# A change to a kernel

A Trainium2 kernel in raw Bass. Each change is traced through the code before it is run; then its result is given, and at the end why.

## The inputs

From the reference program:

~~~python
D_MODEL = 1024
BATCH = 1
SEQ = 1024
DEPTH = 1
DEC_BATCH = 1
DEC_SEQ = 64
PAST_LEN = 512
CHUNK = 64
D_MIX = D_MODEL
POOL_WINDOWS = (2, 4, 8, 16)
POOL_GROUPS = len(POOL_WINDOWS)
POOL_WIDTH = D_MIX // 2
POOL_GROUP_DIM = POOL_WIDTH // POOL_GROUPS
POOL_HIST = max(POOL_WINDOWS) - 1
SB_WIDTH = D_MIX - POOL_WIDTH
SB_HEAD_DIM = 64
SB_HEADS = SB_WIDTH // SB_HEAD_DIM
QBLOCK = 128
N_GROUPS = 4
EXPERTS_PER_GROUP = 4
N_EXPERTS = N_GROUPS * EXPERTS_PER_GROUP
TOP_K = 2
D_EXPERT = D_MODEL // 4
ALPHA = (2 * DEPTH) ** 0.25
BETA = (8 * DEPTH) ** -0.25
LN_EPS = 1e-5
kernel_name = "hybrid_pool_stickbreak_hmoe_stream_step"
_drawn_inputs = setup_inputs
def setup_inputs(seed: int = 0) -> dict:
    key = jax.random.key(seed)
    ks = jax.random.split(key, 24)
    def nrm(k, shape, scale=1.0):
        return jax.random.normal(k, shape, jnp.float32) * scale
    d = D_MODEL
    col_scale = jnp.concatenate([
        jnp.full((POOL_WIDTH,), BETA, jnp.float32),
        jnp.ones((2 * SB_WIDTH,), jnp.float32),
        jnp.full((SB_WIDTH,), BETA, jnp.float32)])
    return {
        'x_prompt': nrm(ks[0], (BATCH, SEQ, d)),
        'x_sample': nrm(ks[1], (DEC_BATCH, DEC_SEQ, d)),
        'c_prompt': nrm(ks[2], (BATCH, d)),
        'c_sample': nrm(ks[3], (DEC_BATCH, d)),
        'cache_k': nrm(ks[4], (DEPTH, DEC_BATCH, PAST_LEN, SB_HEADS, SB_HEAD_DIM)),
        'cache_v': nrm(ks[5], (DEPTH, DEC_BATCH, PAST_LEN, SB_HEADS, SB_HEAD_DIM), BETA),
        'state_pool': nrm(ks[6], (DEPTH, DEC_BATCH, POOL_HIST, POOL_WIDTH), BETA),
        'w_mod': nrm(ks[7], (DEPTH, d, 6 * d), 0.1 * d ** -0.5),
        'b_mod': nrm(ks[8], (DEPTH, 6 * d), 0.02),
        'w_in': nrm(ks[9], (DEPTH, d, POOL_WIDTH + 3 * SB_WIDTH), d ** -0.5) * col_scale,
        'w_pool': nrm(ks[10], (DEPTH, POOL_GROUPS, POOL_GROUP_DIM, POOL_GROUP_DIM), POOL_GROUP_DIM ** -0.5),
        'pool_scale': 1.0 + nrm(ks[11], (DEPTH, POOL_WIDTH), 0.1),
        'w_out': nrm(ks[12], (DEPTH, D_MIX, d), BETA * D_MIX ** -0.5),
        'ln1_g': 1.0 + nrm(ks[13], (DEPTH, d), 0.05),
        'ln1_b': nrm(ks[14], (DEPTH, d), 0.02),
        'ln2_g': 1.0 + nrm(ks[15], (DEPTH, d), 0.05),
        'ln2_b': nrm(ks[16], (DEPTH, d), 0.02),
        'w_group': nrm(ks[17], (DEPTH, d, N_GROUPS), d ** -0.5),
        'b_group': nrm(ks[18], (DEPTH, N_GROUPS), 0.01),
        'w_router': nrm(ks[19], (DEPTH, d, N_EXPERTS), d ** -0.5),
        'b_router': nrm(ks[20], (DEPTH, N_EXPERTS), 0.01),
        'w_up': nrm(ks[21], (DEPTH, N_EXPERTS, d, 2 * D_EXPERT), d ** -0.5),
        'w_down': nrm(ks[22], (DEPTH, N_EXPERTS, D_EXPERT, d), BETA * D_EXPERT ** -0.5),
    }
def setup_inputs(seed=0):
    import zlib
    import numpy as np
    out = dict(_drawn_inputs(seed))
    spreads = {}
    factors = {'cache_k': 5.884,
     'cache_v': 2.904,
     'state_pool': 3.453,
     'ln2_b': 2.859,
     'b_group': 6.268,
     'b_router': 26.479}
    for name, (base, spread) in spreads.items():
        noise = np.random.default_rng([zlib.crc32(name.encode()), seed]).standard_normal(out[name].shape)
        drawn = base * np.exp(spread * noise) if base else spread * noise
        out[name] = __import__('jax').numpy.asarray(drawn.astype(out[name].dtype))
    for name, factor in factors.items():
        out[name] = (out[name] * factor).astype(out[name].dtype)
    return out
~~~

## The kernel

This version passes the check below. Parts that the changes do not touch are left out, as marked.

~~~python
from contextlib import ExitStack, contextmanager
import concourse.bass as bass
from concourse import mybir
ALU = mybir.AluOpType
ACT = mybir.ActivationFunctionType
AX_X = mybir.AxisListType.X
F32 = mybir.dt.float32
F32R = mybir.dt.float32r
BF16 = mybir.dt.bfloat16
I32 = mybir.dt.int32
P = 128
D = 1024
KC = D // P
SEQ, DEC = 1024, 64
NT = SEQ + DEC
PT = SEQ // P
TILES = PT + 1
# ... lines 18 to 20 left out
NMOD = 6 * D
# ... lines 22 to 24 left out
EPS = 1e-5
ALPHA = 2.0 ** 0.25
# ... lines 27 to 29 left out
NG, EPG, NE = 4, 4, 16
DE = 256
SLOT_TILES = (2 * NT - NE) // P + NE
SLOT_TILES_MIN = -(-2 * NT // P)
# ... lines 34 to 36 left out
def rows(i):
    return P if i < PT else DEC
# ... lines 39 to 50 left out
        self.sem, self.n, self.turns = sem, 0, 0
# ... lines 52 to 59 left out
def turns(eng, count, per):
    before = {t: t.n for t in per}
# ... lines 62 to 69 left out
def build(nc, x_prompt, x_sample, c_prompt, c_sample, cache_k, cache_v, state_pool,
# ... lines 71 to 75 left out
    mod_d = dram("mod_d", [2, NMOD])
    x1_d = dram("x1_d", [NT, D])
    hn2_d = dram("hn2_d", [NT + P, D])
    ff_d = dram("ff_d", [NT + P, D])
    with ExitStack() as outer:
# ... lines 81 to 83 left out
        psum = outer.enter_context(nc.psum_tensor("psum", [P, 8, 512], F32))
        logits = osb("logits", [P, TILES, NLOG])
        mhalf = osb("mhalf", [P, 16])
# ... lines 87 to 97 left out
def block_a(nc, ident, mhalf, psum, proj, utail, mod_d, x_prompt, x_sample, c_prompt, c_sample,
            w_mod, b_mod, w_in, state_pool):
    with ExitStack() as ctx:
        def sb(name, shape, dt=F32):
            return ctx.enter_context(nc.sbuf_tensor(name, shape, dt))
        def sem(name):
            return ctx.enter_context(nc.semaphore(name))
# ... lines 105 to 375 left out
    for order, i in enumerate((PT,) + tuple(range(PT))):
# ... lines 377 to 398 left out
    order = {"S": 0, "N": 1, "M0": 2, "M1": 3, "P": 4, "T0": 5, "T1": 6, "R": 7}
    for u in at:
        at[u].sort(key=lambda x: order[x[0]])
    over = [x for u in sorted(at) if u > UNITS for x in at.pop(u)]
# ... lines 403 to 407 left out
def block_b(nc, ident, mhalf, psum, proj, utail, logits, mod_d, x1_d, hn2_d, x_prompt, x_sample,
# ... lines 409 to 412 left out
    with ExitStack() as ctx:
        def sb(name, shape, dt=F32):
            return ctx.enter_context(nc.sbuf_tensor(name, shape, dt))
        def sem(name):
            return ctx.enter_context(nc.semaphore(name))
# ... lines 418 to 430 left out
        psc, ve, rs = small[:, 0:4], small[:, 4:6], small[:, 6:8]
# ... lines 432 to 463 left out
        wo_hi_ready, wo_split, mix_hi_ready, mix_lo_ready = map(sem, ("wo_hi_ready", "wo_split", "mix_hi_ready", "mix_lo_ready"))
        b_const0, b_const = map(sem, ("b_const0", "b_const"))
        kv_turned, k_copied, v_copied = map(sem, ("kv_turned", "k_copied", "v_copied"))
        k_stored = [sem("k_stored0"), sem("k_stored1")]
        out_stored = sem("out_stored")
        tail_turned, tail_copied = map(sem, ("tail_turned", "tail_copied"))
        pool_mixed, pool_copied = map(sem, ("pool_mixed", "pool_copied"))
        z_done, stay_ready, take_ready, left_ready, a_ready = map(sem, ("z_done", "stay_ready", "take_ready", "left_ready", "a_ready"))
        a_turned, aT_copied, pv_done, att_copied = map(sem, ("a_turned", "aT_copied", "pv_done", "att_copied"))
        mix_done, mix_copied = map(sem, ("mix_done", "mix_copied"))
        xb_loaded, res_ready, b_dve = map(sem, ("xb_loaded", "res_ready", "b_dve"))
        var_ready, rstd_ready = map(sem, ("var_ready", "b_rstd_ready"))
        n1_ready, x1_mid, x1_ready, n2_ready, hn2_mid, hn2_ready = map(sem, ("n1_ready", "x1_mid", "x1_ready", "n2_ready", "hn2_mid", "hn2_ready"))
        x1_stored = [sem("x1_stored0"), sem("x1_stored1")]
        hn2_stored = [sem("hn2_stored0"), sem("hn2_stored1")]
        h_turned, h_copied, logits_done, logits_copied = map(sem, ("h_turned", "h_copied", "logits_done", "logits_copied"))
# ... lines 480 to 483 left out
        zeros_ready, ff_zeroed = map(sem, ("zeros_ready", "ff_zeroed"))
# ... lines 485 to 488 left out
        def _(sp):
            sp.dma_start(kc, cache_k[0, 0].rearrange("(s p) h d -> p s (h d)", p=P)).then_inc(kc_loaded, 16)
            for t in range(TILES):
# ... lines 492 to 497 left out
                if t == 3:
# ... lines 499 to 503 left out
                    sp.dma_start(blog[:, 0:NG], b_group[0].partition_broadcast(P)).then_inc(w_loaded, 16)
                    sp.dma_start(blog[:, NG:NLOG], b_router[0].partition_broadcast(P)).then_inc(w_loaded, 16)
# ... lines 506 to 520 left out
            for j in range(TILES):
# ... lines 522 to 529 left out
                sp.dma_start(x1_d[j * P:j * P + rows(j), :].rearrange("p (k c) -> p k c", c=P), tile_of(j)).then_inc(x1_stored[j % 2], 16)
# ... lines 531 to 540 left out
        def _(pool):
# ... lines 542 to 545 left out
            pool.memset(logits[:, PT, :], 0.0).then_inc(b_const, 1)
# ... lines 547 to 556 left out
            for j in range(TILES):
                r, s = rows(j), j % 2
                pool.wait_ge(var_ready, 2 * j + 1)
                pool.tensor_tensor(rs[:, 0:1], ve[:, 0:1], mhalf[:, 0:1], ALU.pow).then_inc(rstd_ready, 1)
                x = tile_of(j)
                pool.wait_ge(n1_ready, j + 1)
                if j < LATE:
                    pool.tensor_tensor(x, x, by_chunk(l1g)[0:r], ALU.mult).then_inc(x1_mid, 1)
                    pool.wait_ge(x1_mid, j + 1)
                pool.tensor_tensor(x, x, by_chunk(l1b)[0:r], ALU.add).then_inc(x1_ready, 1)
                pool.wait_ge(var_ready, 2 * j + 2)
                pool.tensor_tensor(rs[:, 1:2], ve[:, 1:2], mhalf[:, 0:1], ALU.pow).then_inc(rstd_ready, 1)
# ... lines 569 to 573 left out
                if j < LATE:
                    pool.tensor_tensor(x, x, by_chunk(sc2)[0:r], ALU.mult).then_inc(hn2_mid, 1)
                    pool.wait_ge(hn2_mid, j + 1)
                pool.tensor_tensor(x, x, by_chunk(shift)[0:r], ALU.add).then_inc(hn2_ready, 1)
            pool.wait_ge(ff_zeroed, 48)
        @block.tensor
        def _(pe):
# ... lines 581 to 655 left out
            def mix(j, half):
                r, bank = rows(j), mix_bank(j, half)
# ... lines 658 to 668 left out
            def turn_h(j, half):
                r, bank = rows(j), turn_bank(j, half)
# ... lines 671 to 705 left out
        def _(act):
            for t in range(TILES):
# ... lines 708 to 711 left out
                act.activation(k_st[0:r, s, :], psum[0:r, 2 * s, :], ACT.Copy).then_inc(k_copied, 1)
            act.wait_ge(w_loaded, 16 * 7)
            act.wait_ge(tail_turned, 1)
            for b in range(2):
                act.activation(tail_st[:, b, :], psum[0:HIST, 4 + b, :], ACT.Copy).then_inc(tail_copied, 1)
            act.wait_ge(tail_turned, 2)
            act.activation(k_old, psum[:, 0:4, :], ACT.Copy).then_inc(tail_copied, 1)
# ... lines 719 to 731 left out
            def copy_pool(n):
                g, (t0, w) = n // 3, POOL_PIECES[n % 3]
                act.wait_ge(pool_mixed, n + 1)
                act.activation(proj[:, g, t0:t0 + w], psum[:, 7, 0:w], ACT.Copy, scale=psc[:, g:g + 1]).then_inc(pool_copied, 1)
            def copy_aT(u):
# ... lines 737 to 739 left out
                for h in range(2):
# ... lines 741 to 744 left out
                    act.activation(aT[0:m, s, h, 0:nb, 0:r], src, ACT.Copy).then_inc(aT_copied, 1)
            def mix_high(j):
# ... lines 747 to 752 left out
                act.activation(mixin[j][:, 0, :, 0:r], proj[:, 0:KC, j * P:j * P + r], ACT.Copy).then_inc(mix_hi_ready, 1)
            def copy_h(j, half):
                r = rows(j)
                act.wait_ge(h_turned, 2 * j + half + 1)
# ... lines 757 to 759 left out
                act.activation(hn2T[:, 4 * half:4 * half + 4, 0:r], src, ACT.Copy).then_inc(h_copied, 1)
# ... lines 761 to 775 left out
        def _(dve):
# ... lines 777 to 785 left out
            def weights(u):
# ... lines 787 to 798 left out
                dve.tensor_tensor(take[0:r, s, :, 0:n], take[0:r, s, :, 0:n], left[0:r, :, at + 1:at + 1 + n], ALU.mult).then_inc(a_ready, 1)
# ... lines 800 to 804 left out
            def split_wo(k):
# ... lines 806 to 810 left out
                dve.tensor_tensor(wo_lo[:, k, :], raw, wo_hi[:, k, :].bitcast(F32), ALU.subtract).then_inc(wo_split, 1)
            def mix_low(j):
                r = rows(j)
                dve.wait_ge(mix_hi_ready, j + 1)
                dve.tensor_tensor(mixin[j][:, 1, :, 0:r], proj[:, 0:KC, j * P:j * P + r], mixin[j][:, 0, :, 0:r].bitcast(F32),
                                  ALU.subtract).then_inc(mix_lo_ready, 1)
            def copy_mix(j, half):
                r = rows(j)
                dve.wait_ge(mix_done, 2 * j + half + 1)
# ... lines 820 to 824 left out
                dve.tensor_tensor(tile_of(j)[:, 4 * half:4 * half + 4, :], by_chunk(psum[0:r, mix_bank(j, half), :]), by_chunk(gate),
                                  ALU.mult).then_inc(mix_copied, 1)
            def moments(j, which):
# ... lines 828 to 832 left out
                dve.tensor_scalar(ve[0:r, which:which + 1], mv1[0:r, which, 1:2], EPS, None, ALU.add).then_inc(var_ready, 1)
            def residual(j):
# ... lines 835 to 837 left out
                dve.scalar_tensor_tensor(out=x, in0=by_chunk(xb)[0:r], scalar=ALPHA, in1=x, op0=ALU.mult, op1=ALU.add).then_inc(res_ready, 1)
# ... lines 839 to 858 left out
            def copy_logits(j):
                r = rows(j)
                dve.wait_ge(logits_done, j + 1)
                dve.tensor_tensor(logits[0:r, j, :], psum[0:r, 7, 0:NLOG], blog[0:r, :], ALU.add).then_inc(logits_copied, 1)
# ... lines 863 to 877 left out
def block_c(nc, ident, mhalf, psum, logits, mod_d, x1_d, hn2_d, ff_d, w_up, w_down, ln2_g, ln2_b,
            y_prompt, y_sample):
    with ExitStack() as ctx:
        def sb(name, shape, dt=F32):
            return ctx.enter_context(nc.sbuf_tensor(name, shape, dt))
        def sem(name):
            return ctx.enter_context(nc.semaphore(name))
# ... lines 885 to 887 left out
        TC = SLOT_TILES + 4
        UP, DN = KC * 2 * DE, 2 * D
        WE = UP + DN
        we_rows, we_hi = one_room(nc, ctx, [P, NW * WE], ("we_rows", F32), ("we_hi", F32R))
        we_raw, we_lo = one_room(nc, ctx, [P, NW * WE], ("we_raw", F32), ("we_lo", F32R))
        xg = sb("xg", [P, 2, D])
# ... lines 894 to 908 left out
        sel = [sb("sel1", [P, TILES, NE]), sb("sel2", [P, TILES, NE])]
        el = sb("el", [P, TILES, EPG])
        tmp4 = sb("tmp4", [P, TILES, EPG])
        l1, l2 = sb("l1", [P, TILES, 1]), sb("l2", [P, TILES, 1])
        best = sb("best", [P, TILES, 1])
# ... lines 914 to 922 stand in the diff
        base = sb("base", [P, NE])
        sv = sb("sv", [P, TILES, NE])
        slotf = sb("slotf", [P, TILES, 2])
# ... lines 926 to 934 left out
        ont_rows, ont = one_room(nc, ctx, [P, TILES, 2, 3, TC], ("ont_rows", F32), ("ont", F32R))
# ... lines 936 to 947 left out
        cumi = sb("cumi", [P, NE], I32)
        ntile = sb("ntile", [P, 1], I32)
        ids = sb("ids", [P, TC], I32)
        idst = sb("idst", [P, 2], I32)
        idsy = sb("idsy", [P, 2], I32)
        spare = sb("spare", [P, P])
        spare_row = sb("spare_row", [P, 1])
        tokpos = sb("tokpos", [P, TILES, 2])
        sums = sb("sums", [P, TILES])
# ... lines 957 to 963 stand in the diff
        assert room == WE
        x1_room = we_raw[:, room:room + WE]
        row_room = we_rows[:, room:room + WE]
# ... lines 967 to 974 stand in the diff
        up_loaded = [[sem(f"up_loaded{s}_{half}") for half in range(2)] for s in range(NW)]
        down_loaded = [sem(f"down_loaded{s}") for s in range(NW)]
        first_hi, wh_ready, up_ready, down_ready = map(sem, ("first_hi", "wh_ready", "up_ready", "down_ready"))
        gathered = [sem("gathered0"), sem("gathered1")]
        idst_ready, idsy_ready = map(sem, ("idst_ready", "idsy_ready"))
        minus_ready, x_turned, xh_copied, x_lowed, x_ready = map(sem, ("minus_ready", "x_turned", "xh_copied", "x_lowed", "x_ready"))
        up_done, au_copied, act_mid, act_ready = map(sem, ("up_done", "au_copied", "act_mid", "act_ready"))
        act_turned, ah_copied, at_lowed, at_ready = map(sem, ("act_turned", "ah_copied", "at_lowed", "at_ready"))
        down_done, y_copied, scattered, ff_complete = map(sem, ("down_done", "y_copied", "scattered", "ff_complete"))
# ... lines 984 to 992 stand in the diff
            return ap.broadcast_to(list(ap.shape[:-1]) + [n])
        block = ctx.enter_context(nc.Block())
        @block.sync
        def _(sp):
            def tiles_to(e):
                return sp.value_load(cumi[0:1, e:e + 1], min_val=1, max_val=SLOT_TILES + 1)
            def load(e):
                s, at = e % NW, e % NW * WE
                up = w_up[0, e].rearrange("(k p) n -> p k n", p=P)
# ... lines 1002 to 1007 left out
                for half in range(2):
                    a, b = at + half * UP // 2, at + (half + 1) * UP // 2
                    sp.dma_start(we_raw[:, a:b].rearrange("p (k n) -> p k n", k=KC // 2),
                                 up[:, half * KC // 2:(half + 1) * KC // 2, :]).then_inc(up_loaded[s][half], 16)
                if last is not None:
# ... lines 1013 to 1016 left out
            sp.wait_ge(tables_ready, 1)
            for e in range(NW, NE):
                load(e)
# ... lines 1020 to 1031 stand in the diff
            for j in range(TILES):
                dst = y_prompt[0, j * P:(j + 1) * P, :] if j < PT else y_sample[0]
                sp.wait_ge(finished, j + 1)
                sp.dma_start(dst, x1[j][0:rows(j)]).then_inc(out_stored2, 16)
            sp.wait_ge(out_stored2, 16 * TILES)
        @block.vector
        def _(dve):
            step = Tally(r_dve)
            def then(ins):
                step.inc(ins)
                dve.wait_ge(r_dve, step.n)
            G = logits[:, :, 0:NG]
            dve.wait_ge(r_const, 5)
            def pick(dst, v, top):
                then(dve.tensor_reduce(top[:, :, :].rearrange("p t a -> p (t a)"), v, AX_X, ALU.max))
                then(dve.tensor_tensor(tmp4[:, :, :], v, wide(top[:, :, :], 4), ALU.is_equal))
                then(dve.tensor_tensor(tmp4[:, :, :], tmp4[:, :, :], prio[:, None, :].broadcast_to([P, TILES, 4]), ALU.mult))
                then(dve.tensor_reduce(best[:, :, :].rearrange("p t a -> p (t a)"), tmp4[:, :, :], AX_X, ALU.max))
                then(dve.tensor_tensor(dst, tmp4[:, :, :], wide(best[:, :, :], 4), ALU.is_equal))
            pick(goh[:, :, :], G, gmax)
            dve.tensor_tensor(gsh[:, :, :], G, wide(gmax[:, :, :], NG), ALU.subtract).then_inc(r_shift, 1)
            sel4 = sel[0][:, :, :].rearrange("p t (g e) -> p t g e", g=NG)
            then(dve.tensor_tensor(sel4, logits[:, :, NG:NLOG].rearrange("p t (g e) -> p t g e", g=NG),
                                   goh[:, :, :, None].broadcast_to([P, TILES, NG, EPG]), ALU.mult))
            then(dve.tensor_reduce(el[:, :, :], sel[0][:, :, :].rearrange("p t (g e) -> p t e g", g=NG), AX_X, ALU.add))
            pick(oh[0][:, :, :], el[:, :, :], l1)
            then(dve.scalar_tensor_tensor(out=el[:, :, :], in0=oh[0][:, :, :], scalar=-3.0e38, in1=el[:, :, :],
                                          op0=ALU.mult, op1=ALU.add))
            pick(oh[1][:, :, :], el[:, :, :], l2)
            for c in range(2):
                dve.tensor_tensor(e12[c][:, :, :].rearrange("p t (g e) -> p t g e", g=NG),
                                  goh[:, :, :, None].broadcast_to([P, TILES, NG, EPG]),
                                  oh[c][:, :, None, :].broadcast_to([P, TILES, NG, EPG]), ALU.mult).then_inc(r_dve, 1)
# ... lines 1065 to 1069 left out
            dve.tensor_tensor(both[:, :, :], e12[0][:, :, :], e12[1][:, :, :], ALU.add).then_inc(r_both, 1)
# ... lines 1071 to 1106 left out
            then(dve.tensor_tensor(cmp, cum[:, None, :].broadcast_to([P, TC, NE]),
                                   tiota[:, :, None].broadcast_to([P, TC, NE]), ALU.is_le))
            then(dve.tensor_reduce(texpf[:, :], cmp, AX_X, ALU.add))
            dve.tensor_scalar(cumi[:, :], cum[:, :], 1.0, None, ALU.add)
            then(dve.tensor_scalar(texp[:, :], texpf[:, :], float(NE - 1), None, ALU.min))
            dve.wait_ge(r_counts, 2)
            dve.tensor_scalar(ids[:, :], psum[:, 6, 0:TC], spare_row[:, 0:1], None, ALU.add).then_inc(ids_ready, 1)
            then(dve.tensor_scalar(tq[:, :], texp[:, :], 11.0, None, ALU.mult))
            then(dve.tensor_scalar(tq[:, :], tq[:, :], 5, None, ALU.logical_shift_right))
            then(dve.tensor_copy(tqf[:, :], tq[:, :]))
            then(dve.scalar_tensor_tensor(out=tqf[:, :], in0=tqf[:, :], scalar=-float(NW), in1=texp[:, :], op0=ALU.mult, op1=ALU.add))
            then(dve.memset(tpack[:, 0:1], 0.0))
            then(dve.scalar_tensor_tensor(out=tpack[:, 1:TC + 1], in0=tqf[:, :], scalar=16.0, in1=texp[:, :], op0=ALU.mult, op1=ALU.add))
# ... lines 1120 to 1126 stand in the diff
                s, turn = e % NW, e // NW
                parts = ((0, UP // 2, up_loaded[s][0], up_ready), (UP // 2, UP, up_loaded[s][1], up_ready), (UP, WE, down_loaded[s], down_ready))
                for n, (lo, hi, loaded, ready) in enumerate(parts):
                    a, b = s * WE + lo, s * WE + hi
# ... lines 1131 to 1135 left out
                        dve.tensor_copy(we_hi[:, a:b], raw).then_inc(wh_ready, 1)
                        dve.wait_ge(wh_ready, (e - FIRST) * 3 + (n + 1))
                    dve.tensor_tensor(we_lo[:, a:b], raw, we_hi[:, a:b].bitcast(F32), ALU.subtract).then_inc(ready, 1)
            def add_up(j):
# ... lines 1140 to 1148 stand in the diff
                dve.wait_ge(d_sum, j + 1)
                dve.tensor_scalar(mean32[0:r, j:j + 1], sums[0:r, j:j + 1], -1.0 / (32 * D), None, ALU.mult).then_inc(d_mean, 1)
                dve.tensor_scalar(mean[0:r, j:j + 1], sums[0:r, j:j + 1], -1.0 / D, None, ALU.mult).then_inc(d_mean, 1)
            def gain(j):
# ... lines 1153 to 1161 stand in the diff
                if j >= 1:
                    gain(j - 1)
            gain(TILES - 1)
        @block.gpsimd
        def _(pool):
            pool.memset(spare[:, :], 0.0).then_inc(spare_zeroed, 1)
            pool.wait_ge(spare_zeroed, 1)
            pool.dma_start(ff_d[NT:NT + P, :].rearrange("p (k n) -> p k n", n=P),
                           spare[:, None, :].broadcast_to([P, KC, P])).then_inc(scattered, 16)
            pool.iota(spare_row[:, :], [[0, 1]], base=NT, channel_multiplier=1, allow_small_or_imprecise_dtypes=True).then_inc(r_const, 1)
            pool.iota(tiota[:, :], [[1, TC]], base=0, channel_multiplier=0, allow_small_or_imprecise_dtypes=True).then_inc(r_const, 1)
            pool.iota(ciota[:, :], [[1, P]], base=0, channel_multiplier=0, allow_small_or_imprecise_dtypes=True).then_inc(r_const, 1)
# ... lines 1174 to 1180 stand in the diff
            def fetch(t, s, turned, named):
                if turned is not None:
                    pool.wait_ge(x_turned, turned)
                pool.tensor_copy(idst[:, s:s + 1], ids[:, bass.ds(t, 1)]).then_inc(idst_ready, 1)
                pool.wait_ge(idst_ready, named)
# ... lines 1186 to 1193 stand in the diff
                pool.indirect_dma_start(ff_d, bass.IndirectOffsetOnAxis(idsy[:, s:s + 1], 0), yst[:, s, :], None,
                                        compute_op=ALU.add).then_inc(scattered, 16)
            def gate_act(t, turned):
                pool.wait_ge(au_copied, t + 1)
                pool.tensor_tensor(sg[:, :], au[:, 0:DE], sg[:, :], ALU.mult).then_inc(act_mid, 1)
                if turned is not None:
                    pool.wait_ge(act_turned, turned)
                pool.wait_ge(act_mid, t + 1)
                pool.tensor_tensor(actv[:, :], sg[:, :], au[:, DE:2 * DE], ALU.mult).then_inc(act_ready, 1)
            fetch(0, 0, None, 1)
            fetch(1, 1, None, 2)
            fetch(2, 0, 1, 3)
            fetch(3, 1, 2, 4)
# ... lines 1207 to 1232 stand in the diff
                pool.tensor_tensor(x1[j][0:r], x1[j][0:r], l2b[0:r], ALU.add).then_inc(finished, 1)
            power(0)
            for j in range(1, TILES):
# ... lines 1236 to 1239 left out
        def _(act):
            act.activation(minus[:, :], ident[:, :], ACT.Copy, scale=-1.0).then_inc(minus_ready, 1)
# ... lines 1242 to 1245 left out
            for e in range(FIRST):
                for n, (lo, hi, loaded) in enumerate(((0, UP // 2, up_loaded[e][0]), (UP // 2, UP, up_loaded[e][1]), (UP, WE, down_loaded[e]))):
                    a, b = e * WE + lo, e * WE + hi
                    act.wait_ge(loaded, 16)
                    act.activation(we_hi[:, a:b], we_raw[:, a:b], ACT.Copy).then_inc(first_hi, 1)
            def high_x(t, s):
                act.wait_ge(x_turned, t + 1)
                src = psum[:, 0:2, :].rearrange("p b (k c) -> p (b k) c", c=P)
                act.activation(x_hi[:, s, :, :], src, ACT.Copy).then_inc(xh_copied, 1)
            def low_x(t, s):
                act.wait_ge(x_lowed, t + 1)
                src = psum[:, 0:2, :].rearrange("p b (k c) -> p (b k) c", c=P)
                act.activation(x_lo[:, s, :, :], src, ACT.Copy).then_inc(x_ready, 1)
            def high_act(t):
                act.wait_ge(act_turned, t + 1)
                src = psum[:, 3, 0:2 * P].rearrange("p (k c) -> p k c", c=P)
                act.activation(at_hi[:, :, :], src, ACT.Copy).then_inc(ah_copied, 1)
            def low_act(t):
                act.wait_ge(at_lowed, t + 1)
                src = psum[:, 3, 0:2 * P].rearrange("p (k c) -> p k c", c=P)
                act.activation(at_lo[:, :, :], src, ACT.Copy).then_inc(at_ready, 1)
            def swish(t, free):
                act.wait_ge(up_done, t + 2)
                if free is not None:
                    act.wait_ge(act_ready, free)
                act.activation(sg[:, :], psum[:, 2, 0:DE], ACT.Sigmoid)
                act.activation(au[:, :], psum[:, 2, :], ACT.Copy).then_inc(au_copied, 1)
            def copy_y(t, s, free):
                gate = gslot[:, t:t + 1] if isinstance(t, int) else gslot[:, bass.ds(t, 1)]
                act.wait_ge(down_done, t + 2)
                if free is not None:
                    act.wait_ge(scattered, free)
                act.activation(yst[:, s, :], psum[:, 4:6, :].rearrange("p b n -> p (b n)"), ACT.Copy,
                               scale=gate).then_inc(y_copied, 1)
            act.wait_ge(ids_ready, 2)
            high_x(0, 0)
            low_x(0, 0)
            high_x(1, 1)
            low_x(1, 1)
            swish(0, None)
            high_x(2, 0)
            low_x(2, 0)
            high_act(0)
# ... lines 1289 to 1296 stand in the diff
                    low_x(t + 1, 1 - s)
                    high_act(t - 1)
# ... lines 1299 to 1307 stand in the diff
                act.activation(ff[j][0:r], x1[j][0:r], ACT.Square, bias=mean32[0:r, j:j + 1], scale=1.0 / 32,
                               accum_out=var[0:r, j:j + 1]).then_inc(d_var, 1)
            def normalise(j):
                r = rows(j)
                act.wait_ge(gained, j + 1)
                act.wait_ge(d_rstd, j + 1)
                act.activation(x1[j][0:r], x1[j][0:r], ACT.Copy, scale=rs[0:r, j:j + 1]).then_inc(normed, 1)
            spread(0)
            for j in range(1, TILES):
                spread(j)
                normalise(j - 1)
            normalise(TILES - 1)
        @block.tensor
        def _(pe):
# ... lines 1322 to 1328 stand in the diff
                      skip_group_check=True)
            for t in range(PT):
                n = PT - t
                mm = pe.matmul(psum[:, 6, (t + 1) * NE:TILES * NE], ones[:, :], both[:, t:t + 1, :].broadcast_to([P, n, NE]),
                               start=False, stop=(t == PT - 1), skip_group_check=True)
            mm.then_inc(r_counts, 1)
            for t in range(TILES):
                r = rows(t)
                pe.wait_ge(oneh_ready, 1)
                for c in range(2):
                    mm = pe.matmul(psum[:, 6, 0:3 * TC], onp[0:r, t, c, :], ont[0:r, t, c, :, :].rearrange("p n t -> p (n t)"), start=(t == 0 and c == 0),
                                   stop=(t == PT and c == 1))
            mm.then_inc(r_counts, 1)
            pe.wait_ge(tables_ready, 1)
            pe.wait_ge(minus_ready, 1)
            def turn_x(t, s, count, copied):
                pe.wait_ge(gathered[s], count)
                if copied is not None:
                    pe.wait_ge(x_ready, copied)
                for k in range(KC):
                    mm = pe.matmul(psum[:, k // 4, (k % 4) * P:(k % 4 + 1) * P], xg[:, s, k * P:(k + 1) * P], ident[:, :],
                                   start=(k % 4 == 0), stop=(k % 4 == 3), is_transpose=True, skip_group_check=True)
                mm.then_inc(x_turned, 1)
            def lower_x(t, s):
                pe.wait_ge(xh_copied, t + 1)
                for half in range(2):
                    mm = pe.matmul(psum[:, half, :], minus[:, :], x_hi[:, s, 4 * half:4 * half + 4, :].rearrange("p k c -> p (k c)"),
                                   start=False, stop=True, skip_group_check=True)
                mm.then_inc(x_lowed, 1)
            def turn_act(t, copied):
                pe.wait_ge(act_ready, t + 1)
                if copied is not None:
                    pe.wait_ge(at_ready, copied)
                for k in range(2):
                    mm = pe.matmul(psum[:, 3, k * P:(k + 1) * P], actv[:, k * P:(k + 1) * P], ident[:, :],
                                   start=(k == 0), stop=(k == 1), is_transpose=True, skip_group_check=True)
                mm.then_inc(act_turned, 1)
            def lower_act(t):
                pe.wait_ge(ah_copied, t + 1)
                pe.matmul(psum[:, 3, 0:2 * P], minus[:, :], at_hi[:, :, :].rearrange("p k c -> p (k c)"),
                          start=False, stop=True, skip_group_check=True).then_inc(at_lowed, 1)
            def places(t):
                both = pe.value_load(tab[0:1, bass.ds(t, 1)], min_val=0, max_val=4095)
                return [(v & 15, nc.s_assert_within(pe.snap(((v >> 4) & 3) * WE), 0, (NW - 1) * WE,
                                                    skip_runtime_bounds_check_because=MADE_SO)) for v in (both & 63, both >> 6)]
            def up(t, s, place, copied, between):
                e, at = place
                pe.wait_ge(x_ready, t + 1)
                if copied is not None:
                    pe.wait_ge(au_copied, copied)
                for k in range(KC):
                    if k % (KC // 2) == 0:
                        pe.wait_ge(up_ready, e * 2 + (1 + k // (KC // 2)))
                    for x, w in ((x_hi, we_hi), (x_hi, we_lo), (x_lo, we_hi)):
                        mm = pe.matmul(psum[:, 2, :], x[:, s, k, :], w[:, bass.ds(at + k * 2 * DE, 2 * DE)],
                                       start=(k == 0 and x is x_hi and w is we_hi), stop=(k == KC - 1 and x is x_lo))
                    if k == KC - 1:
                        mm.then_inc(up_done, 1)
                    between(k)
            def down(t, place, copied):
                e, at = place
                pe.wait_ge(at_ready, t + 1)
                pe.wait_ge(down_ready, e + 1)
                if copied is not None:
                    pe.wait_ge(y_copied, copied)
                for k in range(2):
                    for x, w in ((at_hi, we_hi), (at_hi, we_lo), (at_lo, we_hi)):
                        for half in range(2):
                            mm = pe.matmul(psum[:, 4 + half, :], x[:, k, :], w[:, bass.ds(at + (UP + k * D + half * 512), 512)],
                                           start=(k == 0 and x is at_hi and w is we_hi), stop=(k == 1 and x is at_lo))
                mm.then_inc(down_done, 1)
# ... lines 1400 to 1402 left out
            def step1(k):
                if k == 2:
                    lower_x(2, 0)
                elif k == 3:
                    turn_act(0, None)
                elif k == 5:
                    lower_act(0)
            turn_x(0, 0, 16, None)
            lower_x(0, 0)
            turn_x(1, 1, 16, 1)
            first, second = places(1)
            up(0, 0, first, None, step0)
# ... lines 1415 to 1438 stand in the diff
_OUTS = [(1, SEQ, D), (1, DEC, D), (1, 1, SEQ, HEADS, DH), (1, 1, SEQ, HEADS, DH), (1, 1, HIST, 512),
         (1, 1, DEC, HEADS, DH), (1, 1, DEC, HEADS, DH), (1, 1, HIST, 512)]
def kernel(**inputs):
# ... lines 1442 to 1455 left out
~~~

## The check

Each version is built for the chip and then run in the instruction-level simulator with its race detector on. The run must end, and the outputs must be finite and agree with the reference within bounds. A version can fail by a data race, a semaphore race, a deadlock, NaN or inf, wrong values, a read of memory that it has not written, or a refusal by the build. The simulator fills memory that was never written with NaN and refuses most reads of bytes that still belong to an earlier tile.

## Change 1, to the kernel above

~~~diff
--- before.py
+++ after.py
@@ -914,9 +914,10 @@
         gates = sb("gates", [P, TILES, 2])
         oh = [sb("oh1", [P, TILES, EPG]), sb("oh2", [P, TILES, EPG])]
         e12 = [sb("e1", [P, TILES, NE]), sb("e2", [P, TILES, NE])]
-        both = sb("both", [P, TILES, NE])
-        tri = sb("tri", [P, P])
-        ones = sb("ones", [P, P])
+        both = sb("both", [P, TILES, NE], BF16)
+        tri = sb("tri", [P, P], BF16)
+        ones = sb("ones", [P, P], BF16)
+        one_row = sb("one_row", [1, P])
         needf = sb("needf", [P, NE])
         needi = sb("needi", [P, NE], I32)
         cum = sb("cum", [P, NE])
@@ -957,7 +958,6 @@
         mean32 = sb("mean32", [P, TILES])
         mean = sb("mean", [P, TILES])
         var = sb("var", [P, TILES])
-        vare = sb("vare", [P, TILES])
         rs = sb("rs2", [P, TILES])
         last_slot = NE - 3
         room = last_slot % NW * WE
@@ -967,8 +967,12 @@
         ff_room = we_raw[:, 2 * WE:3 * WE]
         ff_more = we_rows[:, 2 * WE:3 * WE]
         x1 = [x1_room[:, n * D:(n + 1) * D] for n in range(6)] + [row_room[:, n * D:(n + 1) * D] for n in range(3, 6)]
-        g2p, l2g, l2b = [row_room[:, n * D:(n + 1) * D] for n in range(3)]
-        g2s = ont_rows[:, :, :, :, :].rearrange("p a b c d -> p (a b c d)")[:, 0:D]
+        g2p_row, l2g_row, l2b_row = [row_room[0:1, n * D:(n + 1) * D] for n in range(3)]
+        g2s_row = ont_rows[:, :, :, :, :].rearrange("p a b c d -> p (a b c d)")[0:1, 0:D]
+        l2b, g2s = xg[:, 0, :], xg[:, 1, :]
+        def pair(bank):
+            return psum[:, bank:bank + 2, :].rearrange("p b n -> p (b n)")
+        l2g, g2p, y_room = pair(0), pair(6), [pair(2), pair(4)]
         ff = [ff_room[:, n * D:(n + 1) * D] for n in range(6)] + [ff_more[:, n * D:(n + 1) * D] for n in range(3)]
         r_const, r_dve, r_exp, r_shift, r_both, r_counts = map(sem, ("r_const", "r_dve", "r_exp", "r_shift", "r_both", "r_counts"))
         oneh_ready, tables_ready, ids_ready = map(sem, ("oneh_ready", "tables_ready", "ids_ready"))
@@ -984,9 +988,9 @@
         FF_GROUPS = ((0, 1), (1, 3), (3, 6), (6, TILES))
         ff_in = [sem(f"ff_in{n}") for n in range(len(FF_GROUPS))]
         ff_group = [n for n, (lo, hi) in enumerate(FF_GROUPS) for _ in range(lo, hi)]
-        rest_in, out_stored2, spare_zeroed = map(sem, ("rest_in", "out_stored2", "spare_zeroed"))
+        rows2_in, x1_in, out_stored2, spare_zeroed = map(sem, ("rows2_in", "x1_in", "out_stored2", "spare_zeroed"))
+        row_spread, row_kept = map(sem, ("row_spread", "row_kept"))
         fetch_cleared, scatter_cleared = map(sem, ("fetch_cleared", "scatter_cleared"))
-        REST = 16 * (4 + TILES)
         scaled, d_sum, d_mean, d_var, d_vare, d_rstd, gained, normed, finished = map(
             sem, ("scaled", "d_sum", "d_mean", "d_var", "d_vare", "d_rstd", "gained", "normed", "finished"))
         def wide(ap, n):
@@ -1020,12 +1024,12 @@
             sp.wait_ge(down_ready, last_slot + 1)
             sp.wait_ge(down_done, tiles_to(last_slot))
             sp.wait_ge(r_counts, 2)
-            sp.dma_start(g2p, mod_d[0, 5 * D:6 * D].partition_broadcast(P)).then_inc(rest_in, 16)
-            sp.dma_start(g2s, mod_d[1, 5 * D:6 * D].partition_broadcast(P)).then_inc(rest_in, 16)
-            sp.dma_start(l2g, ln2_g[0].partition_broadcast(P)).then_inc(rest_in, 16)
-            sp.dma_start(l2b, ln2_b[0].partition_broadcast(P)).then_inc(rest_in, 16)
+            sp.dma_start(l2g_row, ln2_g[0:1, :]).then_inc(rows2_in, 16)
+            sp.dma_start(l2b_row, ln2_b[0:1, :]).then_inc(rows2_in, 16)
+            sp.dma_start(g2p_row, mod_d[0:1, 5 * D:6 * D]).then_inc(rows2_in, 16)
+            sp.dma_start(g2s_row, mod_d[1:2, 5 * D:6 * D]).then_inc(rows2_in, 16)
             for j in range(TILES):
-                sp.dma_start(x1[j][0:rows(j)], x1_d[j * P:j * P + rows(j), :]).then_inc(rest_in, 16)
+                sp.dma_start(x1[j][0:rows(j)], x1_d[j * P:j * P + rows(j), :]).then_inc(x1_in, 16)
             sp.wait_ge(ff_complete, 1)
             for j in range(TILES):
                 sp.dma_start(ff[j][0:rows(j)], ff_d[j * P:j * P + rows(j), :]).then_inc(ff_in[ff_group[j]], 16)
@@ -1120,7 +1124,7 @@
             then(dve.scalar_tensor_tensor(out=tab[:, :], in0=tpack[:, 1:TC + 1], scalar=64.0, in1=tpack[:, 0:TC], op0=ALU.mult, op1=ALU.add))
             then(dve.tensor_scalar(ntile[:, :], cum[:, NE - 1:NE], 1.0, None, ALU.add))
             then(dve.tensor_scalar(ntile[:, :], ntile[:, :], 1, None, ALU.logical_shift_right))
-            dve.tensor_scalar(ntile[:, :], ntile[:, :], 1, None, ALU.subtract).then_inc(tables_ready, 1)
+            dve.tensor_scalar(ntile[:, :], ntile[:, :], 2, None, ALU.subtract).then_inc(tables_ready, 1)
             then(dve.tensor_copy(gslot[:, :], psum[:, 6, TC:2 * TC]))
             dve.tensor_tensor(gslot[:, :], psum[:, 6, 2 * TC:3 * TC], gslot[:, :], ALU.add).then_inc(ids_ready, 1)
             for e in range(NE):
@@ -1140,9 +1144,10 @@
                 r = rows(j)
                 lo, hi = FF_GROUPS[ff_group[j]]
                 dve.wait_ge(ff_in[ff_group[j]], 16 * (hi - lo))
-                dve.tensor_tensor(ff[j][0:r], ff[j][0:r], (g2p if j < PT else g2s)[0:r], ALU.mult).then_inc(scaled, 1)
+                y = y_room[j % 2][0:r]
+                dve.tensor_tensor(y, ff[j][0:r], (g2p if j < PT else g2s)[0:r], ALU.mult).then_inc(scaled, 1)
                 dve.wait_ge(scaled, j + 1)
-                dve.scalar_tensor_tensor(out=x1[j][0:r], in0=x1[j][0:r], scalar=ALPHA, in1=ff[j][0:r],
+                dve.scalar_tensor_tensor(out=x1[j][0:r], in0=x1[j][0:r], scalar=ALPHA, in1=y,
                                          op0=ALU.mult, op1=ALU.add, accum_out=sums[0:r, j:j + 1]).then_inc(d_sum, 1)
             def centre(j):
                 r = rows(j)
@@ -1153,9 +1158,12 @@
                 r = rows(j)
                 dve.wait_ge(d_mean, 2 * j + 2)
                 dve.wait_ge(d_var, j + 1)
+                dve.tensor_scalar(var[0:r, j:j + 1], var[0:r, j:j + 1], EPS, None, ALU.add).then_inc(d_vare, 1)
                 dve.scalar_tensor_tensor(out=x1[j][0:r], in0=x1[j][0:r], scalar=mean[0:r, j:j + 1], in1=l2g[0:r],
                                          op0=ALU.add, op1=ALU.mult).then_inc(gained, 1)
-            dve.wait_ge(rest_in, REST)
+            dve.wait_ge(x1_in, 16 * TILES)
+            dve.wait_ge(row_spread, 4)
+            dve.wait_ge(row_kept, 2)
             for j in range(TILES):
                 add_up(j)
                 centre(j)
@@ -1174,7 +1182,8 @@
             pool.iota(tokid[:, :], [[P, TILES]], base=-NT, channel_multiplier=1, allow_small_or_imprecise_dtypes=True).then_inc(r_const, 1)
             pool.iota(prio[:, :], [[-1, 4]], base=4, channel_multiplier=0, allow_small_or_imprecise_dtypes=True).then_inc(r_const, 1)
             pool.memset(ones[:, :], 1.0).then_inc(r_const, 1)
-            pool.wait_ge(r_const, 6)
+            pool.memset(one_row[:, :], 1.0).then_inc(r_const, 1)
+            pool.wait_ge(r_const, 7)
             pool.affine_select(out=tri[:, :], in_=ones[:, :], compare_op=ALU.is_gt, fill=0.0, base=0,
                                pattern=[[1, P]], channel_multiplier=-1).then_inc(r_const, 1)
             pool.wait_ge(ids_ready, 1)
@@ -1186,8 +1195,8 @@
                 pool.sem_inc(fetch_cleared, 1)
                 pool.indirect_dma_start(xg[:, s, :], None, hn2_d, bass.IndirectOffsetOnAxis(idst[:, s:s + 1], 0)).then_inc(gathered[s], 16)
             def scatter(t, s, done):
+                pool.tensor_copy(idsy[:, s:s + 1], ids[:, bass.ds(t, 1)]).then_inc(idsy_ready, 1)
                 pool.wait_ge(scattered, done)
-                pool.tensor_copy(idsy[:, s:s + 1], ids[:, bass.ds(t, 1)]).then_inc(idsy_ready, 1)
                 pool.wait_ge(y_copied, t + 1)
                 pool.wait_ge(idsy_ready, t + 1)
                 pool.sem_inc(scatter_cleared, 1)
@@ -1207,26 +1216,28 @@
             gate_act(0, None)
             fetch(4, 0, 3, 5)
             gate_act(1, 1)
-            more = pool.value_load(ntile[0:1, 0:1], min_val=SLOT_TILES_MIN // 2, max_val=SLOT_TILES // 2 - 1)
-            with pool.Fori(1, more + 1) as i:
+            less = pool.value_load(ntile[0:1, 0:1], min_val=SLOT_TILES_MIN // 2 - 1, max_val=SLOT_TILES // 2 - 2)
+            with pool.Fori(1, less + 1) as i:
                 for s in range(2):
                     t = i * 2 + s
                     fetch(t + 3, 1 - s, t + 2, t + 4)
                     scatter(t - 2, s, i * 32 + 16 * s - 16)
                     gate_act(t, t)
-            scatter(more * 2, 0, more * 32 + 16)
-            scatter(more * 2 + 1, 1, more * 32 + 32)
-            pool.wait_ge(gathered[0], more * 16 + 48)
-            pool.wait_ge(gathered[1], more * 16 + 32)
-            pool.wait_ge(scattered, more * 32 + 48)
+            for s in range(2):
+                t = less * 2 + 2 + s
+                scatter(t - 2, s, less * 32 + 336 * s - 16)
+                gate_act(t, t)
+            scatter(less * 2 + 2, 0, less * 32 + 48)
+            scatter(less * 2 + 3, 1, less * 32 + 64)
+            pool.wait_ge(gathered[0], less * 16 + 48)
+            pool.wait_ge(gathered[1], less * 16 + 32)
+            pool.wait_ge(scattered, less * 32 + 80)
             pool.sem_inc(ff_complete, 1)
-            pool.wait_ge(rest_in, REST)
+            pool.wait_ge(row_kept, 1)
             def power(j):
                 r = rows(j)
-                pool.wait_ge(d_var, j + 1)
-                pool.tensor_scalar(vare[0:r, j:j + 1], var[0:r, j:j + 1], EPS, None, ALU.add).then_inc(d_vare, 1)
                 pool.wait_ge(d_vare, j + 1)
-                pool.tensor_tensor(rs[0:r, j:j + 1], vare[0:r, j:j + 1], mhalf[0:r, 0:1], ALU.pow).then_inc(d_rstd, 1)
+                pool.tensor_tensor(rs[0:r, j:j + 1], var[0:r, j:j + 1], mhalf[0:r, 0:1], ALU.pow).then_inc(d_rstd, 1)
             def offset(j):
                 r = rows(j)
                 pool.wait_ge(normed, j + 1)
@@ -1289,8 +1300,8 @@
             low_act(0)
             swish(1, 1)
             copy_y(0, 0, None)
-            more = act.value_load(ntile[0:1, 0:1], min_val=SLOT_TILES_MIN // 2, max_val=SLOT_TILES // 2 - 1)
-            with act.Fori(1, more + 1) as i:
+            less = act.value_load(ntile[0:1, 0:1], min_val=SLOT_TILES_MIN // 2 - 1, max_val=SLOT_TILES // 2 - 2)
+            with act.Fori(1, less + 1) as i:
                 for s in range(2):
                     t = i * 2 + s
                     high_x(t + 1, 1 - s)
@@ -1299,9 +1310,22 @@
                     low_act(t - 1)
                     swish(t, t)
                     copy_y(t - 1, 1 - s, i * 32 + 16 * s - 16)
-            high_act(more * 2 + 1)
-            low_act(more * 2 + 1)
-            copy_y(more * 2 + 1, 1, more * 32 + 16)
+            for s in range(2):
+                t = less * 2 + 2 + s
+                if s == 0:
+                    high_x(t + 1, 1)
+                    low_x(t + 1, 1)
+                high_act(t - 1)
+                low_act(t - 1)
+                swish(t, t)
+                copy_y(t - 1, 1 - s, less * 32 + 336 * s - 16)
+            high_act(less * 2 + 3)
+            low_act(less * 2 + 3)
+            copy_y(less * 2 + 3, 1, less * 32 + 48)
+            act.wait_ge(row_spread, 2)
+            act.activation(l2b, pair(2), ACT.Copy).then_inc(row_kept, 1)
+            act.wait_ge(row_spread, 4)
+            act.activation(g2s, pair(4), ACT.Copy).then_inc(row_kept, 1)
             def spread(j):
                 r = rows(j)
                 act.wait_ge(d_mean, 2 * j + 1)
@@ -1322,7 +1346,7 @@
             pe.sem_inc(down_done, 1)
             pe.sem_inc(up_done, 1)
             pe.wait_ge(r_both, 1)
-            pe.wait_ge(r_const, 7)
+            pe.wait_ge(r_const, 8)
             for t in range(TILES):
                 pe.matmul(psum[:, 7, 0:NE], ones[:, :], both[:, t, :], start=(t == 0), stop=(t == PT))
             pe.matmul(psum[:, 6, 0:TILES * NE], tri[:, :], both[:, :, :].rearrange("p t e -> p (t e)"), start=True, stop=False,
@@ -1415,24 +1439,42 @@
             turn_x(2, 0, 32, 2)
             up(1, 1, second, 1, step1)
             down(0, first, None)
-            more = pe.value_load(ntile[0:1, 0:1], min_val=SLOT_TILES_MIN // 2, max_val=SLOT_TILES // 2 - 1)
-            with pe.Fori(1, more + 1) as i:
+            less = pe.value_load(ntile[0:1, 0:1], min_val=SLOT_TILES_MIN // 2 - 1, max_val=SLOT_TILES // 2 - 2)
+            def tile(t, s, gathers):
+                def steps(k):
+                    if k == 2 and gathers is not None:
+                        lower_x(t + 1, 1 - s)
+                    elif k == 3:
+                        turn_act(t - 1, t - 1)
+                    elif k == 5:
+                        lower_act(t - 1)
+                if gathers is not None:
+                    turn_x(t + 1, 1 - s, gathers, t + 1)
+                before, this = places(t)
+                up(t, s, this, t, steps)
+                down(t - 1, before, t - 1)
+            with pe.Fori(1, less + 1) as i:
                 for s in range(2):
-                    t = i * 2 + s
-                    def steps(k):
-                        if k == 2:
-                            lower_x(t + 1, 1 - s)
-                        elif k == 3:
-                            turn_act(t - 1, t - 1)
-                        elif k == 5:
-                            lower_act(t - 1)
-                    turn_x(t + 1, 1 - s, i * 16 + 16 * (s + 1), t + 1)
-                    before, this = places(t)
-                    up(t, s, this, t, steps)
-                    down(t - 1, before, t - 1)
-            turn_act(more * 2 + 1, more * 2 + 1)
-            lower_act(more * 2 + 1)
-            down(more * 2 + 1, places(more * 2 + 2)[0], more * 2 + 1)
+                    tile(i * 2 + s, s, i * 16 + 16 * (s + 1))
+            tile(less * 2 + 2, 0, less * 16 + 32)
+            tile(less * 2 + 3, 1, None)
+            def spread(row, banks):
+                for half in range(2):
+                    mm = pe.matmul(banks[:, half * 512:half * 512 + 512], one_row[:, :], row[:, half * 512:half * 512 + 512],
+                                   start=True, stop=True)
+                mm.then_inc(row_spread, 1)
+            pe.wait_ge(rows2_in, 64)
+            pe.wait_ge(x_ready, less * 2 + 4)
+            spread(l2g_row, l2g)
+            turn_act(less * 2 + 3, less * 2 + 3)
+            lower_act(less * 2 + 3)
+            down(less * 2 + 3, places(less * 2 + 4)[0], less * 2 + 3)
+            pe.wait_ge(au_copied, less * 2 + 4)
+            pe.wait_ge(at_ready, less * 2 + 4)
+            spread(l2b_row, pair(2))
+            spread(g2p_row, g2p)
+            pe.wait_ge(y_copied, less * 2 + 4)
+            spread(g2s_row, pair(4))
 _INS = ["x_prompt", "x_sample", "c_prompt", "c_sample", "cache_k", "cache_v", "state_pool",
         "w_mod", "b_mod", "w_in", "w_pool", "pool_scale", "w_out", "ln1_g", "ln1_b", "ln2_g", "ln2_b",
         "w_group", "b_group", "w_router", "b_router", "w_up", "w_down"]
~~~

### Trace

1. Hunks in order.
 - `both`, `tri`, `ones` become BF16; `one_row` [1,P] is new.
 - `vare` is dropped.
 - `g2p_row`, `l2g_row`, `l2b_row` and `g2s_row` are one-partition rows. `l2b`, `g2s` are `xg` slots 0 and 1. `l2g` is PSUM banks 0-1, `g2p` banks 6-7, `y_room` banks 2-3 and 4-5.
 - `rest_in` splits into `rows2_in` and `x1_in`; `row_spread`, `row_kept` are new.
 - SP loads four rows instead of broadcasts.
 - `ntile` subtracts 2 instead of 1.
 - `add_up` writes `y` in PSUM; `gain` adds EPS to `var` in place.
 - Pool: an extra memset, `r_const` 7; the `idsy` copy moves above the `scattered` wait.
 - Pool, ACT and PE loops run `less` pairs, with one pair peeled by hand.
 - ACT keeps `l2b`, `g2s`; PE waits `r_const` 8 and spreads rows by matmul.

2. BF16 counts. `both` is the sum of two different one-hots, so it holds 0 or 1; `ones` and `tri` also hold 0 or 1. bf16 represents these exactly and PSUM accumulates in fp32. No value is lost.

3. `r_const`. The memories `spare_row`, `tiota`, `ciota`, `tokid`, `prio` give 5, `ones` 6, `one_row` 7, `tri` 8. Pool waits for 7 before `affine_select`, and PE waits `r_const, 8`. The DVE wait at 5 still covers the iotas issued first. The new count agrees, and `one_row` is written before PE reads it.

4. Loop bounds. `SLOT_TILES` = 2160 // 128 + 16 = 32 and `SLOT_TILES_MIN` = 17. The old range of `more` was 8 to 15; the new range of `less` is 7 to 14, and `less` = `more` - 1. The tiles processed are 0 and 1, then 2 to 2·less+1 in the loop, then 2·less+2 and 2·less+3 peeled: 2·less+4 in all, equal to the old 2·more+2. The count is right.

5. Gathers. Pool fetches 0 to 4, then t+3 up to 2·less+4. Slot 0 takes less+3 gathers, slot 1 takes less+2; `less * 16 + 48` and `less * 16 + 32` agree. PE: `tile(less * 2 + 2, 0, less * 16 + 32)` turns tile 2·less+3 from slot 1, whose gather is number less+2, so 16·less+32 agrees. The last tile passes None and turns nothing.

6. Scatter counting in the loop. `scattered` starts with 16 from the zero fill, and scatter k brings it to 16·(k+2). In the loop, `scatter(t - 2, s, i * 32 + 16 * s - 16)` waits for 16·(t-1), which is the completion of scatter t-3. For i = 1, s = 0 that is 16, the zero fill. For i = 1, s = 1 it is 32, scatter 0. For i = less, s = 1 it is 32·less, scatter 2·less-2. Every scatter waits for the one before it.

7. Does moving the `idsy` copy above the wait overwrite indices in use? Scatter k writes column k % 2, last read by scatter k-2. The call for scatter k-1 had already waited for 16·k, the completion of k-2, on the same Pool queue. In the loop this closes by the previous call's `pool.wait_ge(scattered, done)`.

8. The peeled pair. Continuing the pattern with i = less+1 gives 32·less+16 for s = 0 and 32·less+32 for s = 1. The printed line is `scatter(t - 2, s, less * 32 + 336 * s - 16)`.
 - s = 0 gives 32·less-16, weaker by 32.
 - s = 1 gives 32·less+320, stronger by 288.
 With less = 7: the values needed are 240 and 256; the code waits for 208 and 544.

9. Can 32·less+320 ever be reached? The increments of `scattered` are the zero fill (16) and one 16 per scatter. All 2·less+4 scatters together reach 32·less+80, and this is also the final printed wait, `pool.wait_ge(scattered, less * 32 + 80)`. With less = 7 the maximum is 304 against 544; with less = 14 it is 528 against 768. At that wait, moreover, only scatters 0 to 2·less have been issued, so the value stands at 32·less+32. A DMA completion raises the semaphore by its 16 only. The Pool queue stops at scatter 2·less+1 for ever.

10. ACT carries the same form: `copy_y(t - 1, 1 - s, less * 32 + 336 * s - 16)`. For s = 1, `act.wait_ge(scattered, free)` also asks for 32·less+320 before tile 2·less+2 is copied. ACT stops there too, so `y_copied` stays at 2·less+2. PE then lacks `at_ready` 2·less+4 and stops in the last `down`. `ff_complete` is never raised, and SP never loads `ff`. No other engine increments `scattered` in the printed lines.

11. The weak s = 0 waits. Pool's 32·less-16 was already met before scatter 2·less-2 was issued. `y_copied` 2·less+1 comes from `copy_y(2·less, 0, 32·less)`, which proves scatter 2·less-2 done, but nothing proves scatter 2·less-1 done. Scatter 2·less can therefore be in flight with it, both accumulating into `ff_d`. The Trainium skill's DMA page says accumulating DMAs that touch the same bytes need the earlier semaphore, since an addition landing in between is lost. On ACT, `copy_y(2·less+1, 1, 32·less-16)` rewrites `yst` slot 1, which scatter 2·less-1 reads, with the same missing wait. In time these accesses precede the hang. A whole tile of matmuls (24 for `up`, 12 for `down`) separates the issue of scatter 2·less-1 from either access, so on the likely schedule the DMA has landed; the overlap is possible rather than certain.

12. Tail buffers. `spread(l2g_row, l2g)` writes banks 0-1 after `x_ready` 2·less+4, when ACT's last `low_x` is done. Banks 2-3 wait for `au_copied` and `at_ready`; banks 4-5 wait for `y_copied`. Each DVE instruction in `add_up` and `gain` takes one tensor from PSUM (`g2p`, `y` or `l2g`) beside one from SBUF, which is legal, and `y` is fp32. `g2s` is in SBUF.

13. `l2b` into `xg[:, 0, :]`: is it ordered after the surplus gather of tile 2·less+4 into slot 0? Only Pool waits for `gathered[0]` at 16·less+48, and ACT's `row_spread` 2 does not follow from that in the printed lines. This is a possible second race, but ACT reaches that instruction only after the wait of step 10, so it is never met.

14. Weighing. The wait for 32·less+320 exceeds every increment that exists, on two engines and for any routing, so the run cannot end. The weak waits of step 11 come earlier and could be reported first if the detector judges by ordering alone. They depend on timing otherwise. The forecast is a hang, with a data race on `yst` or `ff_d` as the alternative.

Verdict before the run: it deadlocks (chance of passing: 2 in 100).

### Result

The version failed with a data race.

~~~text
RaceCondition: Single-core race (core 0)
READ(ff_d) without proper synchronization with prior op WRITE(ff_d) that updates scattered to 336, but this READ only waited on scattered >= 320. Both are SDMA packets (numbered per (queue, engine) ring, over the whole run, in the order their producers registered them): prior is packet #52 on SWDGE queue 0 (qPoolDynamic) engine 0; current is packet #53 on SWDGE queue 0 (qPoolDynamic) engine 0: same ring (engine 0), but no packet from #52 up to (not including) #53 carries DMB, and a bit on the later packet itself orders nothing before it. Remedy: DMB on the earlier packet (or one between them)  [cut]
Prior Instruction I-6010 :  PL DMACopy out=[dt.float32@ff_d_set:[[1024, 1216], [1, 1024]]] in=[dt.float32@yst_set+1024:[[2048, 128], [1, 1024]], dt.int32@idsy_set+1:[[2, 128], [1, 1]], R[Pool_last_index_6008]] queue=qPoolDynamic mode=Copy oob_is_err=True cce_op=AluOpType.add single_packet=False ant_dge_precooked=False  update:S[scattered]+=16
Current Instruction I-6039 :  PL DMACopy out=[dt.float32@ff_d_set:[[1024, 1216], [1, 1024]]] in=[dt.float32@yst_set:[[2048, 128], [1, 1024]], dt.int32@idsy_set:[[2, 128], [1, 1]], R[Pool_last_index_6037]] queue=qPoolDynamic mode=Copy oob_is_err=True cce_op=AluOpType.add single_packet=False ant_dge_precooked=False  update:S[scattered]+=16
~~~

## Trying a fix

Steps 8 and 11 found it. With `less` = 10, scatter 19 brings `scattered` to 336, while scatter 20 has only 320 behind it, from `copy_y`. Both peeled calls, steps 8 and 10, need `less * 32 + 16 * s + 16`; step 13's surplus gather needs its own wait.

~~~diff
--- before.py
+++ after.py
@@ -1226,5 +1226,5 @@
             for s in range(2):
                 t = less * 2 + 2 + s
-                scatter(t - 2, s, less * 32 + 336 * s - 16)
+                scatter(t - 2, s, less * 32 + 16 * s + 16)
                 gate_act(t, t)
             scatter(less * 2 + 2, 0, less * 32 + 48)
@@ -1319,8 +1319,9 @@
                 low_act(t - 1)
                 swish(t, t)
-                copy_y(t - 1, 1 - s, less * 32 + 336 * s - 16)
+                copy_y(t - 1, 1 - s, less * 32 + 16 * s + 16)
             high_act(less * 2 + 3)
             low_act(less * 2 + 3)
             copy_y(less * 2 + 3, 1, less * 32 + 48)
+            act.wait_ge(gathered[0], less * 16 + 48)
             act.wait_ge(row_spread, 2)
             act.activation(l2b, pair(2), ACT.Copy).then_inc(row_kept, 1)
~~~

With `less` = 10 the peeled waits become 336 and 352, the completions of scatters 19 and 20, on Pool and ACT alike; both are reachable. The added wait at 208 counts the 13 gathers of slot 0, all issued in or before the Pool loop, so it cannot block. It orders the write of `l2b` after the surplus gather. The remaining risk is a fault in the reused PSUM banks or rows, which the race hid. Chance of passing: 86 in 100.

The patched version stopped with an error in the simulator.

~~~text
RuntimeError: Attempt to wait on semaphore #139 finished but uncleared and last updated by proj_copied
~~~

### A second try, on top of the first

The reported race is gone, and a fault that it hid shows. The message names semaphore #139, `finished`, still holding what `proj_copied` left: the number was used by an earlier block. SP waits on `finished` once the `ff` loads are issued. `finished` is the last name in its `map(sem, ...)`, and the change allocates three more before it: `rest_in` became `rows2_in` and `x1_in`, and `row_spread` and `row_kept` are new. The likely cause, resting on left-out allocation, is that the larger total pushes the last name onto an uncleared number. A repair can restore the former total. One semaphore can count all 4 + `TILES` loads; `r_counts`, raised only by PE to 2, can go on to 6, and `minus_ready`, raised only by ACT to 1, to 3.

~~~diff
--- before.py
+++ after.py
@@ -989,6 +989,5 @@
         ff_in = [sem(f"ff_in{n}") for n in range(len(FF_GROUPS))]
         ff_group = [n for n, (lo, hi) in enumerate(FF_GROUPS) for _ in range(lo, hi)]
-        rows2_in, x1_in, out_stored2, spare_zeroed = map(sem, ("rows2_in", "x1_in", "out_stored2", "spare_zeroed"))
-        row_spread, row_kept = map(sem, ("row_spread", "row_kept"))
+        rows2_in, out_stored2, spare_zeroed = map(sem, ("rows2_in", "out_stored2", "spare_zeroed"))
         fetch_cleared, scatter_cleared = map(sem, ("fetch_cleared", "scatter_cleared"))
         scaled, d_sum, d_mean, d_var, d_vare, d_rstd, gained, normed, finished = map(
@@ -1030,5 +1029,5 @@
             sp.dma_start(g2s_row, mod_d[1:2, 5 * D:6 * D]).then_inc(rows2_in, 16)
             for j in range(TILES):
-                sp.dma_start(x1[j][0:rows(j)], x1_d[j * P:j * P + rows(j), :]).then_inc(x1_in, 16)
+                sp.dma_start(x1[j][0:rows(j)], x1_d[j * P:j * P + rows(j), :]).then_inc(rows2_in, 16)
             sp.wait_ge(ff_complete, 1)
             for j in range(TILES):
@@ -1162,7 +1161,7 @@
                 dve.scalar_tensor_tensor(out=x1[j][0:r], in0=x1[j][0:r], scalar=mean[0:r, j:j + 1], in1=l2g[0:r],
                                          op0=ALU.add, op1=ALU.mult).then_inc(gained, 1)
-            dve.wait_ge(x1_in, 16 * TILES)
-            dve.wait_ge(row_spread, 4)
-            dve.wait_ge(row_kept, 2)
+            dve.wait_ge(rows2_in, 16 * (4 + TILES))
+            dve.wait_ge(r_counts, 6)
+            dve.wait_ge(minus_ready, 3)
             for j in range(TILES):
                 add_up(j)
@@ -1234,5 +1233,5 @@
             pool.wait_ge(scattered, less * 32 + 80)
             pool.sem_inc(ff_complete, 1)
-            pool.wait_ge(row_kept, 1)
+            pool.wait_ge(minus_ready, 2)
             def power(j):
                 r = rows(j)
@@ -1324,8 +1323,8 @@
             copy_y(less * 2 + 3, 1, less * 32 + 48)
             act.wait_ge(gathered[0], less * 16 + 48)
-            act.wait_ge(row_spread, 2)
-            act.activation(l2b, pair(2), ACT.Copy).then_inc(row_kept, 1)
-            act.wait_ge(row_spread, 4)
-            act.activation(g2s, pair(4), ACT.Copy).then_inc(row_kept, 1)
+            act.wait_ge(r_counts, 4)
+            act.activation(l2b, pair(2), ACT.Copy).then_inc(minus_ready, 1)
+            act.wait_ge(r_counts, 6)
+            act.activation(g2s, pair(4), ACT.Copy).then_inc(minus_ready, 1)
             def spread(j):
                 r = rows(j)
@@ -1464,6 +1463,6 @@
                     mm = pe.matmul(banks[:, half * 512:half * 512 + 512], one_row[:, :], row[:, half * 512:half * 512 + 512],
                                    start=True, stop=True)
-                mm.then_inc(row_spread, 1)
-            pe.wait_ge(rows2_in, 64)
+                mm.then_inc(r_counts, 1)
+            pe.wait_ge(rows2_in, 16 * (4 + TILES))
             pe.wait_ge(x_ready, less * 2 + 4)
             spread(l2g_row, l2g)
~~~

The block again allocates as many semaphores as the version that passed, so `finished` should get its former number. The merged load count is awaited only in full, and the `x1` loads wait for nothing later, so PE cannot block on them. The increments added to `r_counts` and `minus_ready` follow the counted ones on the same engine. The risks are a left-out use of these two, or a clearing scheme that does not depend on the total. Chance of passing: 77 in 100.

The patched version passed the check.

The run confirms the peeled waits and a set that fits the semaphores; the chip was not tried. Neither the gather wait nor the merging was tested alone. The allocation was guessed from left-out lines, and reading "finished" as the name `finished` is unproven, since "finished but uncleared" can be a state. "needs its own wait" is false: ACT's `less * 32 + 48` already covers that gather. PE now also waits for all `x1` loads before `spread(l2g_row, l2g)`. The second patch clears no semaphore: it only brings the number of names back to the former total.

## Why change 1 failed

The Trainium skill's DMA page gives the rule: the same queue does not order two DMAs, and an accumulate beside another access of the same bytes can lose an addition. Before the change the pair was the loop's last trip, `i` = `less` + 1, and `i * 32 + 16 * s - 16` supplied the waits. Loss needs a shared row and an overlap in time. Apart from that, the code's second wait would hang a chip (not run).

The second fault has another rule: a semaphore must be cleared of an earlier user's count before it is waited on. The change adds three semaphores to block_c. The run with fewer names passed, which fits a total that reaches an uncleared number.

The trace in hindsight. Step 11 had the reported pair exactly: "nothing proves scatter 2·less-1 done". Step 14 went wrong by ranking it below the hang because the weak waits "depend on timing otherwise". It named the case of a detector that judges by ordering alone but did not settle it. The checker judges by what each access waited on, and scatter 2·less is issued before either engine reaches the 32·less+320 wait, so the race is certain and first.

Step 10 is also false in a detail. PE does not get as far as the last `down`: `turn_act(less * 2 + 3, ...)` waits for `act_ready` 2·less+4, and that `gate_act` stands behind the blocked scatter on Pool. Step 3 writes "memories" for iotas. Step 12's "Each" is too wide: the new `tensor_scalar` on `var` and the last tile's multiply by `g2s` read no PSUM tensor; none of the printed ones reads two, so its conclusion holds. Step 7's argument fails for k = 2·less+1: the call for scatter 2·less waits only for 32·less-16, not 16·k = 32·less+16, so the moved `idsy` copy can rewrite column 1 while scatter 2·less-1 is not proved done. The edit in `scatter` cures it too.

Step 13's doubt about `l2b` is answered by the printed lines. ACT's `copy_y(less * 2 + 3, 1, less * 32 + 48)` sees scatter 2·less+1 complete. That scatter was issued after the surplus gather, and by the DMA page its semaphore writes land after each engine's earlier writes. The patched version's wait on `gathered[0]` repeats that order.

Step 1 lists new semaphores, but the trace never counts them: `rest_in` becomes two, and `row_spread` and `row_kept` are added. The refused wait on #139 showed only after the race was cured.

To carry over. When loop trips are peeled, put the next loop index into each wait formula for both s = 0 and s = 1. If one wait is too weak and a later one unreachable, rank the unordered DMA first when it is issued before the blocked wait. Count the semaphores that a change adds as well.
